# A change to a kernel

A Trainium2 kernel in Tile. Each change is traced through the code before it is run; then its result is given, and at the end why.

## The inputs

From the reference program:

~~~python
D_MODEL = 1024
BATCH = 1
SEQ = 128
DEPTH = 1
DEC_BATCH = 1
DEC_SEQ = 1024
PAST_LEN = 128
GRID_W = 64
HEAD_SIZE = 64
D_RWKV = D_MODEL // 2
N_HEADS_RWKV = D_RWKV // HEAD_SIZE
D_CONV = D_MODEL // 2
CONV_WIDTH = 3
LORA_DECAY = 64
LORA_ICLR = 64
D_FF = 2816
N_DIR = 2
N_MOD = 9
N_NORMS = 6
EPS_RMS = 1e-6
EPS_GN = 64e-5
HALF_STEP = 0.5
D_IN = 4 * D_RWKV + 3 * D_CONV + 2 * D_MODEL
kernel_name = "bidir_rwkv7_shortconv_macaron_prefix_dit_step"
_first_inputs = setup_inputs
_narrow_inputs = setup_inputs
~~~

The reference program's inputs, by name, type and shape:

~~~text
x_prompt: float32 [1, 128, 1024]
x_sample: float32 [1, 1024, 1024]
c: float32 [1, 1024]
state_rwkv: float32 [1, 1, 2, 8, 64, 64]
c_ctx: float32 [1024]
w_mod: float32 [1, 1024, 9216]
b_mod: float32 [1, 9216]
norm_g: float32 [1, 6, 1024]
ffn1_w13: float32 [1, 1024, 5632]
ffn1_w2: float32 [1, 2816, 1024]
ffn2_w13: float32 [1, 1024, 5632]
ffn2_w2: float32 [1, 2816, 1024]
w_in: float32 [1, 1024, 5632]
mu_shift: float32 [1, 2, 2, 1024]
decay_w0: float32 [1, 2, 512]
decay_w1: float32 [1, 2, 1024, 64]
decay_w2: float32 [1, 2, 64, 512]
iclr_a0: float32 [1, 2, 512]
iclr_a1: float32 [1, 2, 1024, 64]
iclr_a2: float32 [1, 2, 64, 512]
k_k: float32 [1, 512]
k_a: float32 [1, 512]
r_k: float32 [1, 8, 64]
gn_gain: float32 [1, 512]
gn_bias: float32 [1, 512]
conv_w: float32 [1, 3, 512]
conv_b: float32 [1, 512]
w_branch_a: float32 [1, 512, 1024]
w_branch_b: float32 [1, 512, 1024]
w_out: float32 [1, 1024, 1024]
~~~

## The kernel

This version passes the check below. Parts that the changes do not touch are left out, as marked.

~~~python
from contextlib import ExitStack
import numpy as np
import concourse.bass as bass
import concourse.tile as tile
from concourse import mybir
from concourse._compat import with_exitstack
F32 = mybir.dt.float32
F32R = mybir.dt.float32r
I32 = mybir.dt.int32
AF = mybir.ActivationFunctionType
ALU = mybir.AluOpType
AX = mybir.AxisListType
PSUM = bass.MemoryType.PSUM
DRAM = bass.MemoryType.DRAM
D = 1024
NCTX = 128
NLAT = 1024
T = NCTX + NLAT
FF = 2816
CDEC = float(np.exp(-0.5))
NT = 3
TW = T // NT
LEAD = 3000
SEGS = [[(0, 128, 0), (128, 384, 1)], [(0, 384, 1)], [(0, 384, 1)]]
C_ID, C_BO, C_MF, C_MB, C_SM, C_SEL, C_ONE, C_E, C_N = 0, 128, 256, 384, 512, 772, 774, 776, 856
# ... lines 26 to 49 left out
def body(ctx: ExitStack, tc: tile.TileContext, I: dict, y_prompt, y_sample, new_state):
    nc = tc.nc
    V, G, S, PE, SP = nc.vector, nc.gpsimd, nc.scalar, nc.tensor, nc.sync
    def pool(stack, name, bufs=1, space=None):
        kw = {} if space is None else {"space": space}
        return stack.enter_context(tc.tile_pool(name=name, bufs=bufs, **kw))
    per = pool(ctx, "per")
# ... lines 57 to 66 left out
        return psp.tile([128, TW], F32, name=name, tag=tag, bufs=1 if tag in ("yy", "oc") else 2)
# ... lines 68 to 71 left out
    ident = cst[:, C_ID:C_ID + 128]
    bones = cst[:, C_BO:C_BO + 128]
    masks = [cst[:, C_MF:C_MF + 128], cst[:, C_MB:C_MB + 128]]
# ... lines 75 to 92 left out
    rkvd = [[dram.tile([128, T], F32, name=f"rkvd{i}_{p}") for p in range(4)] for i in range(3)]
    thd_ = [[[dram.tile([128, T], F32, name=f"thd{d}{i}{p}") for p in range(4)] for i in range(2)] for d in range(2)]
    kkd = [dram.tile([128, T], F32, name=f"kkd{p}") for p in range(4)]
# ... lines 96 to 106 left out
        S.activation(out=hi, in_=src, func=AF.Copy)
        V.tensor_tensor(out=lo, in0=src, in1=hi.bitcast(F32), op=ALU.subtract)
    def load_w(src, nk):
        out = []
        with tc.high_priority(offset=LEAD):
            for k0 in range(0, nk, 4):
                n = min(4, nk - k0)
                st = wp["st"].tile([128, 4, 128], F32, name="wst", tag="wst")
# ... lines 115 to 132 left out
        V.tensor_scalar(out=h, in0=x, scalar1=-0.5, scalar2=None, op0=ALU.mult)
        V.tensor_scalar(out=y.bitcast(I32), in0=x.bitcast(I32), scalar1=1, scalar2=None, op0=ALU.arith_shift_right)
        V.tensor_scalar(out=y.bitcast(I32), in0=y.bitcast(I32), scalar1=-1, scalar2=0x5F3759DF, op0=ALU.mult, op1=ALU.add)
# ... lines 136 to 142 left out
        V.tensor_scalar(out=x, in0=ps[:, :n], scalar1=scale, scalar2=eps, op0=ALU.mult, op1=ALU.add)
        return newton(x, n)
    def compact(sq, n, rhs, nr, scale, eps, tag="sc"):
        ps = psp.tile([128, 16], F32, name="cps", tag=tag, bufs=1 if tag == "oc" else 2)
# ... lines 147 to 150 left out
        ps = psp.tile([128, TW], F32, name="bcps", tag="sc")
# ... lines 152 to 154 left out
        S.activation(out=bc, in_=ps, func=AF.Copy)
# ... lines 156 to 171 left out
    def sq_acc(ssum, src, first, tag="t", eng=G):
# ... lines 173 to 195 left out
    def mod_direct(mp, hc):
        ps = psp.tile([128, 512], F32, name="mps", tag="sq")
        for k0 in range(0, 8, 2):
            st = mp.tile([128, 2, 512], F32, name="wmod", tag="wmod")
# ... lines 200 to 202 left out
        row = mp.tile([2, 512], F32, name="mrow", tag="mst", bufs=3)
        S.activation(out=row, in_=ps[0:2], func=AF.Copy)
        ps = psp.tile([128, 4, 2], F32, name="mpt", tag="sq")
# ... lines 206 to 209 left out
        V.tensor_tensor(out=mod[:, j0:j0 + n], in0=ps, in1=BM[:, j0:j0 + n].unsqueeze(2).to_broadcast([128, n, 2]), op=ALU.add)
    def mod_half(mp, hc):
        acc = [mp.tile([128, 512], F32, name=f"macc{c}", tag=f"macc{c}", bufs=1) for c in range(2)]
        for k in range(8):
            st = mp.tile([128, 512], F32, name="wmod", tag="mst", bufs=3)
# ... lines 215 to 231 left out
    def mod_pre(name, n, jscale):
        t_ = per.tile([128, 8, 2], F32, name="g_" + name)
        V.scalar_tensor_tensor(out=t_, in0=chunk_(jscale), scalar=1.0, in1=ng(n), op0=ALU.add, op1=ALU.mult)
        return t_
    def mod_post(name, n, jgate, f):
        t_ = per.tile([128, 8, 2], F32, name="p_" + name)
        V.scalar_tensor_tensor(out=t_, in0=chunk_(jgate), scalar=f, in1=ng(n), op0=ALU.mult, op1=ALU.mult)
        return t_
    GROUPS = [3] * 6 + [4]
    def ffn(ap_, op_, sp, w13, w2, lead, between, done, each=None):
# ... lines 242 to 244 left out
        for gi, gn in enumerate(GROUPS):
            first, last = gi == 0, gi == len(GROUPS) - 1
            A = {}
# ... lines 248 to 288 left out
    with ExitStack() as ph:
        op_ = pool(ph, "outp", 1)
        sp = pool(ph, "sp", 1)
        with ExitStack() as p0:
            xr_p = pool(p0, "xr", 2)
            mdp = pool(p0, "md", 4)
            X = [[op_.tile([128, TW], F32, name=f"x{k}_{t}", tag=f"o{k}_{t}") for t in range(NT)] for k in range(8)]
            rows = xr_p.tile([16, 128], F32, name="rows0", tag="crow")
# ... lines 297 to 308 left out
            rows = xr_p.tile([128, 128], F32, name="rows2", tag="xrow2", bufs=1)
            r0 = 0
# ... lines 311 to 345 left out
            prenorm(0, [X[k][0] for k in range(8)], bcs[0], g0, chunk_(0))
            for t in (1, 2):
                rs0 = x_third(t)
                prenorm(t, [X[k][t] for k in range(8)], bcast(rs0, sp), g0, chunk_(0))
            ps = psp.tile([128, 128], F32, name="pr2", tag="sc")
            PE.transpose(ps[:, 0:r0], rows[0:r0], ident[0:r0, 0:r0])
            V.tensor_copy(par[:, 128:128 + r0], ps[:, 0:r0])
            for k in range(8):
                for t in range(NT):
                    SP.dma_start(xd[k][t], X[k][t])
# ... lines 356 to 371 left out
    with ExitStack() as ph:
# ... lines 373 to 377 left out
        def rows_of(name, tag, src, k, eng):
            ps = psp.tile([128, 3, 128], F32, name="pfl", tag="sc")
            for i in range(3):
                PE.transpose(ps[:, i], src[:, i * 128:(i + 1) * 128], ident)
            dst = hp.tile([128, 3, 128], F32, name=name, tag=f"{tag}{k}_0")
            if eng is S:
                S.activation(out=dst, in_=ps, func=AF.Copy)
            else:
                V.tensor_copy(dst, ps)
            return dst
        def between(f):
            if f == 1:
                env["p5"] = mod_post("5", 5, 8, 0.5)
        xt, ot = [], []
        def each(m, o):
            a = tmp("of")
            for lo, hi, c in SEGS[2]:
                S.activation(out=a[:, lo:hi], in_=o[:, lo:hi], func=AF.Copy, scale=env["p5"][:, m, c:c + 1])
            ot.append(rows_of("ot", "hl", a, m, V))
# ... lines 397 to 406 stand in the diff
                    x = tmp("xf")
                    SP.dma_start(x, xd[k][2])
                    xt.append(rows_of("xt", "hh", x, k, S))
            postnorm(t, O, ss, env["p5"], False, False, xpool, sp)
            for i in range(3):
                tt = 3 * t + i
                orow = sp.tile([128, D], F32, name="orow", tag="orow", bufs=2)
                for hf in range(2):
                    ps = psp.tile([128, 4, 128], F32, name="pto", tag="sc")
                    for k in range(4):
                        PE.transpose(ps[:, k], O[hf * 4 + k][t][:, i * 128:(i + 1) * 128], ident)
                    S.activation(out=orow[:, hf * 512:(hf + 1) * 512], in_=ps.rearrange("p a b -> p (a b)"), func=AF.Copy)
                SP.dma_start(y_prompt[0] if tt == 0 else y_sample[0, (tt - 1) * 128:tt * 128], orow)
        ffn(ap_, op_, sp, I["ffn2_w13"][0], I["ffn2_w2"][0], [(0, 1), (2,)], between, done, each)
def mixer(nc, tc, pool, env):
    class E:
        pass
    e = E()
    e.__dict__.update(env)
    V, G, S, PE, SP, I = e.V, e.G, e.S, e.PE, e.SP, e.I
    split, load_w, dense, hx, newton, compact = e.split, e.load_w, e.dense, e.hx, e.newton, e.compact
    ident, bones, masks, smask, sel, ones, per = e.ident, e.bones, e.masks, e.smask, e.sel, e.ones, e.per
    unit = e.unit
    rkvd, thd_, kkd, bvd, gd, gad, gbd, yad, cbvd, xd = e.rkvd, e.thd_, e.kkd, e.bvd, e.gd, e.gad, e.gbd, e.yad, e.cbvd, e.xd
    hh, hl = e.hh, e.hl
    dram = e.dram
    def small(name, n):
        return per.tile([128, n], F32, name=name)
    hw0, ha0 = small("hw0", 8), small("ha0", 8)
    V.tensor_scalar(out=hw0, in0=e.W0, scalar1=0.5, scalar2=None, op0=ALU.mult)
    V.tensor_scalar(out=ha0, in0=e.A0, scalar1=0.5, scalar2=None, op0=ALU.mult)
    c1, c0, c02 = small("c1", 4), small("c0", 4), small("c02", 4)
# ... lines 439 to 444 stand in the diff
    cw2, cb2 = small("cw2", 12), small("cb2", 4)
    V.tensor_scalar(out=cw2, in0=e.CW_, scalar1=0.5, scalar2=None, op0=ALU.mult)
    V.tensor_scalar(out=cb2, in0=e.CB_, scalar1=0.5, scalar2=None, op0=ALU.mult)
    w_in = I["w_in"][0]
    NI = 18
    nd = [dram.tile([2, 16, 1024], F32, name=f"nd{i}") for i in range(NI)]
    xdd = [dram.tile([2, 16, 1024], F32, name=f"xdd{i}") for i in range(NI)]
    with ExitStack() as ph:
        st = pool(ph, "scan_static")
        sc = pool(ph, "scan", 1)
        s2 = pool(ph, "scan2", 2)
        q2 = pool(ph, "q2", 2)
        q1 = pool(ph, "q1", 1)
        ps_, tmp = e.psp, e.tmp
        SG = st.tile([128, 4, 65], F32, name="sg")
# ... lines 460 to 470 stand in the diff
            return lst[(cnt[key] - 1) % len(lst)]
        def proj(col, evac, ts=range(NT)):
            w = load_w(w_in[:, col:col + 128], 8)
            for t in ts:
                ps = ps_.tile([128, TW], F32, name="pj", tag="mm")
                dense(ps, w, 8, hx(t))
                evac(t, ps)
        def to_dram(dst, func=AF.Copy, mk=None, **kw):
            def f(t, ps):
                o = mk() if mk else tmp("fso", tag="s")
                S.activation(out=o, in_=ps, func=func, **kw)
                SP.dma_start(dst[:, t * TW:(t + 1) * TW], o)
            return f
        def job_rkv(p, parts=(range(NT),)):
            for ts in parts:
                for i in range(3):
                    proj(i * 512 + p * 128, to_dram(rkvd[i][p]), ts)
        def job_g(p):
            proj(1536 + p * 128, to_dram(gd[p], AF.Tanh, scale=0.5))
        def job_gate(m):
            proj(3584 + m * 128, to_dram(gad[m], AF.Tanh, scale=0.5))
            proj(3584 + 1024 + m * 128, to_dram(gbd[m], AF.Tanh, scale=0.5))
        def job_conv(j):
            u_ = {}
            def ev_cc(t, ps):
                u_[t] = tmp("ccs")
                S.activation(out=u_[t], in_=ps, func=AF.Copy)
            def ev_xc(t, ps):
# ... lines 499 to 501 left out
                S.activation(out=c, in_=u, func=AF.Identity, scale=cw2[:, 4 + j:5 + j], bias=cb2[:, j:j + 1])
                segs = [(0, 1, 128), (128, 4, 64)] if t == 0 else [(0, 6, 64)]
                for o, n, w_ in segs:
                    uu = u[:, o:o + n * w_].rearrange("p (n w) -> p n w", w=w_)
                    cc = c[:, o:o + n * w_].rearrange("p (n w) -> p n w", w=w_)
                    V.scalar_tensor_tensor(out=cc[:, :, 1:], in0=uu[:, :, :w_ - 1], scalar=cw2[:, j:j + 1], in1=cc[:, :, 1:], op0=ALU.mult, op1=ALU.add)
                    V.scalar_tensor_tensor(out=cc[:, :, :w_ - 1], in0=uu[:, :, 1:], scalar=cw2[:, 8 + j:9 + j], in1=cc[:, :, :w_ - 1], op0=ALU.mult, op1=ALU.add)
                u_[t] = c
            def ev_cb(t, ps):
                o = tmp("fso", tag="s")
                V.tensor_tensor(out=o, in0=u_[t], in1=ps, op=ALU.mult)
                SP.dma_start(cbvd[j][:, t * TW:(t + 1) * TW], o)
# ... lines 514 to 516 left out
        def job_lora(d):
            w = s2.tile([128, 8, 128], F32, name="lw", tag="AB0")
            SP.dma_start(w[:, :, 0:64], I["decay_w1"][0, d].rearrange("(k p) m -> p k m", p=128))
            SP.dma_start(w[:, :, 64:128], I["iclr_a1"][0, d].rearrange("(k p) m -> p k m", p=128))
            wb32 = s2.tile([128, 8, 128], F32, name="lwb", tag="AB0")
# ... lines 522 to 524 left out
            wa32 = s2.tile([128, 8, 128], F32, name="lwa", tag="AB1")
            V.tensor_tensor(out=wa32, in0=w, in1=wb32, op=ALU.subtract)
            def parts(src, p0, t0, p1, t1):
                hi, lo = (p0.tile([128, 8, 128], F32R, name="lph", tag=t0), p1.tile([128, 8, 128], F32R, name="lpl", tag=t1))
                split(hi, lo, src)
                return [(hi[:, k], lo[:, k]) for k in range(8)]
            wa = parts(wa32, s2, "S0", s2, "S0")
            wb = parts(wb32, s2, "S1", s2, "S1")
            w2s = s2.tile([128, 8, 128], F32, name="lw2", tag="AB1")
            G.memset(w2s, 0.0)
            SP.dma_start(w2s[0:64, 0:4], I["decay_w2"][0, d].rearrange("r (k m) -> r k m", m=128))
            SP.dma_start(w2s[64:128, 4:8], I["iclr_a2"][0, d].rearrange("r (k m) -> r k m", m=128))
            w2 = parts(w2s, sc, "un", sc, "lm")
            zs = YL
            for t in range(NT):
                ps = ps_.tile([128, TW], F32, name="lz", tag="sc")
                dense(ps, wb, 8, hx(t))
                S.activation(out=zs[:, t * TW:(t + 1) * TW], in_=ps, func=AF.Copy)
            for t in range(NT):
                ps = ps_.tile([128, TW], F32, name="lz", tag="sc")
                dense(ps, wa, 8, hx(t))
                z = tmp("lzs")
                S.activation(out=z, in_=ps, func=AF.Copy)
                for o0, s0, n in shifted(t, d):
                    V.tensor_tensor(out=z[:, o0:o0 + n], in0=z[:, o0:o0 + n], in1=zs[:, s0:s0 + n], op=ALU.add)
# ... lines 550 to 553 left out
                for i in range(2):
                    for p in range(4):
                        ps2 = ps_.tile([128, TW], F32, name="lo2", tag="sq")
                        dense(ps2, [w2[i * 4 + p]], 1, [(zh, zl)])
                        to_dram(thd_[d][i][p], AF.Tanh, mk=lambda: q2.tile([128, 512], F32, name="lfo", tag="bk")[:, :TW], scale=0.5, bias=(hw0, ha0)[i][:, d * 4 + p:d * 4 + p + 1])(t, ps2)
        def shifted(t, d):
            out = []
            for s0, s1 in ((0, NCTX), (NCTX, T)):
                a, b = max(t * TW, s0), min((t + 1) * TW, s1)
                if a >= b:
                    continue
                if d == 0:
                    a = max(a, s0 + 1)
                else:
                    b = min(b, s1 - 1)
                out.append((a - t * TW, a - 1 if d == 0 else a + 1, b - a))
            return out
        def bload(src, t0, n, tag):
            a = q2.tile([128, 256], F32, name=tag, tag=tag)[:, :n]
            SP.dma_start(a, src[:, t0:t0 + n])
            return a
        def stage_a(p, t0, n, zv, z0):
# ... lines 576 to 587 stand in the diff
            S.activation(out=a, in_=k, func=AF.Square, scale=e.KK_[:, p:p + 1])
            rs = compact(a, nt, sel, 2, 1.0, 1e-12, "oc")
            rb = q1.tile([128, 2, 2, 64], F32, name="rb", tag="o2")
            V.tensor_copy(rb[:, :nt], rs.rearrange("p (i h) -> p i h", h=2).unsqueeze(3).to_broadcast([128, nt, 2, 64]))
            ps = ps_.tile([128, 256], F32, name="kkb", tag="oc", bufs=1)[:, :n]
            for i in range(nt):
                PE.transpose(ps[:, i * 128:(i + 1) * 128], rb[:, i].rearrange("p h k -> p (h k)"), ident)
# ... lines 595 to 604 stand in the diff
            G.tensor_tensor(out=b, in0=b, in1=k, op=ALU.mult)
            V.scalar_tensor_tensor(out=b, in0=r, scalar=rk4[:, p:p + 1], in1=b, op0=ALU.mult, op1=ALU.mult)
# ... lines 607 to 613 stand in the diff
            a = q1.tile([128, 256], F32, name=tag, tag=tag)[:, :n]
            SP.dma_start(a, src[:, t0:t0 + n])
            return a
        def zblock(p, b):
            return ZV[b + 1] if b in (1, 2) else ZV[(p % 2) * 4 + (b == 3)]
        def prepare(p, b):
            stage_a(p, NCTX + b * 256, 256, zblock(p, b), 0)
        def operands(p, d, b, A, it):
            stage_b(p, d, NCTX + b * 256, 256, A, 0, it)
        def stage_b(p, d, t0, n, A, s0, it):
# ... lines 624 to 632 stand in the diff
            L = q1.tile([128, 4, 65], F32, name="fl", tag="fl")[:, :nb]
            fl = "p s t -> p (s t)"
            V.tensor_tensor_scan(out=L.rearrange(fl), data0=smask[:, :nb * 65], data1=sg.rearrange(fl), initial=0.0, op0=ALU.mult, op1=ALU.add)
            Fd = q1.tile([128, 4, 65], F32, name="ff", tag="ff")[:, :nb]
            Gd = q1.tile([128, 4, 65], F32, name="gg", tag="gg")[:, :nb]
            S.activation(out=Fd, in_=L, func=AF.Exp, scale=-CDEC)
            S.activation(out=Gd, in_=L, func=AF.Exp, scale=CDEC)
            if d == 0:
# ... lines 641 to 672 stand in the diff
            ps = t_.ap[0][0]
            return bass.AP(tensor=t_.tensor, offset=t_.offset + r * ps, ap=[[4 * ps, 32], [1, n]])
        def solve(A, it):
            un = sc.tile([128, 1152], F32, name="un", tag="un")
            for r in range(4):
                (SP, S)[r % 2].dma_start(lanes(un, r, 1024), nd[it].rearrange("d u x -> (d u) x"))
            Lm = sc.tile([128, 1024], F32, name="lm", tag="lm")
            V.tensor_copy(Lm[0:64].rearrange("p (i j) -> p j i", j=32), un[0:64, 0:1024].rearrange("p (a b) -> p a b", b=32))
            S.activation(out=Lm[64:128], in_=un[64:128, 0:1024], func=AF.Copy)
            V.memset(ap_(Lm, 0, [(33, 32)]), 1.0)
            X8 = sc.tile([128, 320], F32, name="x8", tag="x8")
            S.activation(out=X8.rearrange("p (b x) -> p b x", b=4), in_=unit.unsqueeze(1).to_broadcast([128, 4, 80]), func=AF.Copy)
            RR = sc.tile([128, 48], F32, name="rr", tag="rr")
            def dot(out, a, b, dims):
                n = int(np.prod(dims))
                pv = ap_(un, 0, [(n // int(np.prod(dims[:k + 1])), dims[k]) for k in range(3)])
                V.tensor_tensor(out=pv, in0=a, in1=b, op=ALU.mult)
                V.tensor_reduce(out=out, in_=pv, axis=AX.X, op=ALU.add)
            for m in range(1, 8):
                dot(ap_(X8, m, [(80, 4), (8, 10)]), ap_(Lm, 32 * m, [(264, 4), (0, 10), (1, m + 1)]), ap_(X8, 0, [(80, 4), (8, 10), (1, m + 1)]), (4, 10, m + 1))
            V.tensor_copy(ap_(YS, 0, [(72, 4), (32, 2), (1, 8)]), ap_(X8, 64, [(80, 4), (8, 2), (1, 8)]))
            for B in range(1, 4):
                n, w = 2 * B, 8 * B
                dot(ap_(RR, 0, [(8, n), (1, 8)]), ap_(Lm, 32 * w, [(0, n), (32, 8), (1, w)]), ap_(YS, 0, [(32, n), (0, 8), (1, w)]), (n, 8, w))
                dot(ap_(YS, w, [(32, n), (1, 8)]), ap_(X8, 80 * B, [(0, n), (1, 8), (8, 8)]), ap_(RR, 0, [(8, n), (0, 8), (1, 8)]), (n, 8, 8))
# ... lines 698 to 784 stand in the diff
            tg = oload(gd[p], t0, n, "ok")
            ps = ps_.tile([128, 256], F32, name="gm", tag="oc", bufs=1)[:, :n]
            PE.matmul(ps, bones, y, start=True, stop=True)
            yc = q1.tile([128, 256], F32, name="yc_", tag="o1")[:, :n]
            V.scalar_tensor_tensor(out=yc, in0=ps, scalar=-1.0 / 64, in1=y, op0=ALU.mult, op1=ALU.add)
            a = q1.tile([128, 256], F32, name="ysq", tag="o2")[:, :n]
            S.activation(out=a, in_=yc, func=AF.Square)
            rs = compact(a, nt, sel, 2, 1.0 / 64, 64e-5, "oc")
            rb = q1.tile([128, 2, 2, 64], F32, name="rb2", tag="o3")
            V.tensor_copy(rb[:, :nt], rs.rearrange("p (i h) -> p i h", h=2).unsqueeze(3).to_broadcast([128, nt, 2, 64]))
            ps = ps_.tile([128, 256], F32, name="gv", tag="oc", bufs=1)[:, :n]
            for i in range(nt):
                PE.transpose(ps[:, i * 128:(i + 1) * 128], rb[:, i].rearrange("p h k -> p (h k)"), ident)
            V.tensor_tensor(out=yc, in0=yc, in1=ps, op=ALU.mult)
            V.scalar_tensor_tensor(out=yc, in0=yc, scalar=gg4[:, p:p + 1], in1=bv, op0=ALU.mult, op1=ALU.add)
            o = q1.tile([128, 256], F32, name="yo", tag="o4")[:, :n]
            V.scalar_tensor_tensor(out=o, in0=tg, scalar=1.0, in1=yc, op0=ALU.add, op1=ALU.mult)
            SP.dma_start(yad[p][:, t0:t0 + n], o)
# ... lines 803 to 836 stand in the diff
                        c = i if d == 0 else 1 - i
# ... lines 838 to 852 stand in the diff
            job_lora(0)
            job_lora(1)
        items = [(p, q) for p in range(4) for q in range(4)] + [(4, 0), (4, 1)]
        fill = {0: [(job_rkv, 1), (job_g, 0)], 1: [(job_rkv, 2), (job_conv, 0)], 2: [(job_rkv, 3), (job_g, 1)],
                3: [(job_g, 2), (job_conv, 1)], 4: [(job_g, 3), (job_conv, 2)], 5: [(job_conv, 3), (job_gate, 0)],
                6: [(job_gate, 1)], 7: [(job_gate, 2)], 8: [(job_gate, 3)], 9: [(job_gate, 4)]}
        late = (5, 6, 7)
        A = {}
        def front(i):
            p, q = items[i]
            A[i] = item_bufs()
            if p < 4:
                operands(p, 0, q, A[i], i)
                operands(p, 1, 3 - q, A[i], i)
            else:
                for pp in range(2):
                    for d in range(2):
                        stage_b(2 * q + pp, d, 0, 128, A[i], 2 * pp, i)
        def ahead(i):
# ... lines 872 to 874 left out
            if p == 4:
                for pp in range(2):
                    stage_a(2 * q + pp, 0, 128, ZV[q], 2 * pp)
            elif q == 0:
                prepare(p, 0)
                prepare(p, 3)
            elif q == 1:
# ... lines 882 to 889 left out
        with chain():
            front(0)
            solve(A[0], 0)
        with beside():
            ahead(1)
        for i, (p, q) in enumerate(items):
            with chain():
                if i + 1 < NI:
                    front(i + 1)
                if p < 4:
                    seq_latent(p, q, A[i], A.get(i + 1) if q < 3 else None)
                else:
                    seq_ctx(q, A[i])
                if i + 1 < NI:
                    solve(A[i + 1], i + 1)
# ... lines 905 to 919 left out
        for nm, src in (("a", yad), ("b", cbvd)):
# ... lines 921 to 985 left out
~~~

## The check

Each version is built for the chip and then run in the instruction-level simulator with its race detector on. The run must end, and the outputs must be finite and agree with the reference within bounds. A version can fail by a data race, a semaphore race, a deadlock, NaN or inf, wrong values, a read of memory that it has not written, or a refusal by the build. The simulator fills memory that was never written with NaN and refuses most reads of bytes that still belong to an earlier tile. Tile gives a tile its slot at its first write; tiles of one tag take their slots in the order in which the code first writes them, while other ready work may be reordered; a deadlock over slots is found when the kernel is built.

## Change 1, to the kernel above

~~~diff
--- before.py
+++ after.py
@@ -397,10 +397,15 @@
         def done(t, O, ss):
             if t == 2:
                 rs = compact(ss, 3, ones, 1, 1.0 / D, 1e-6)
-                for k in range(8):
+                for k in (5, 0, 6, 1, 2, 7, 3, 4):
                     for i in range(3):
-                        V.scalar_tensor_tensor(out=ot[k][:, i], in0=ot[k][:, i], scalar=rs[:, i:i + 1], in1=xt[k][:, i], op0=ALU.mult, op1=ALU.add)
-                    (SP, S)[k % 2].dma_start(y_sample[0, 640:1024, k * 128:(k + 1) * 128].rearrange("(i p) m -> p i m", p=128), ot[k])
+                        if k < 5:
+                            V.scalar_tensor_tensor(out=ot[k][:, i], in0=ot[k][:, i], scalar=rs[:, i:i + 1], in1=xt[k][:, i], op0=ALU.mult, op1=ALU.add)
+                        else:
+                            S.activation(out=ot[k][:, i], in_=ot[k][:, i], func=AF.Copy, scale=rs[:, i:i + 1])
+                    if k >= 5:
+                        G.tensor_tensor(out=ot[k], in0=ot[k], in1=xt[k], op=ALU.add)
+                    SP.dma_start(y_sample[0, 640:1024, k * 128:(k + 1) * 128].rearrange("(i p) m -> p i m", p=128), ot[k])
                 return
             if t == 0:
                 for k in range(8):
@@ -439,6 +444,13 @@
     V.tensor_scalar(out=c1, in0=e.KA_, scalar1=0.5, scalar2=None, op0=ALU.mult)
     V.tensor_scalar(out=c0, in0=e.KA_, scalar1=-0.5, scalar2=1.0, op0=ALU.mult, op1=ALU.add)
     V.tensor_scalar(out=c02, in0=c0, scalar1=2.0, scalar2=None, op0=ALU.mult)
+    fa2, fb2 = ([small(f"{n}{x}", 4) for x in range(2)] for n in ("fa", "fb"))
+    for x in range(2):
+        V.memset(fa2[x], -0.5)
+        V.memset(fb2[x], -0.5)
+        kr = slice(64 - 64 * x, 128 - 64 * x)
+        V.tensor_copy(fa2[x][kr], c1[kr])
+        V.tensor_copy(fb2[x][kr], c0[kr])
     rk4, gg4, gb4 = small("rk4", 4), small("gg4", 4), small("gb4", 4)
     for dst, src in ((rk4, e.RK_), (gg4, e.GG_), (gb4, e.GB_)):
         V.tensor_scalar(out=dst, in0=src, scalar1=0.25, scalar2=None, op0=ALU.mult)
@@ -460,11 +472,11 @@
         YS = st.tile([128, 256], F32, name="ys")
         YL = st.tile([128, T], F32, name="yl")
         ZV = [st.tile([128, 4, 128], F32, name=f"zv{i}") for i in range(6)]
-        RZ = [st.tile([128, 128], F32, name=f"rz{i}") for i in range(2)]
         UB = [st.tile([128, 128], F32, name=f"ub{i}") for i in range(5)]
         G.memset(SG[:, :, 0:1], 0.0)
-        for t_ in ZV + RZ + UB + [YS]:
+        for t_ in UB + [YS]:
             G.memset(t_, 0.0)
+        HR = [slice(0, 64), slice(64, 128)]
         cnt = {"u": 0}
         def rot(lst, key):
             cnt[key] += 1
@@ -576,12 +588,7 @@
             nt, nb = n // 128, n // 64
             r = oload(rkvd[0][p], t0, n, "or")
             k = oload(rkvd[1][p], t0, n, "ok")
-            v = q1.tile([128, 320], F32, name="lv", tag="lv")
-            if t0 == 0:
-                SP.dma_start(v[:, 0:64], rkvd[2][p][:, 0:64])
-                SP.dma_start(v[:, 64:64 + n], rkvd[2][p][:, 0:n])
-            else:
-                SP.dma_start(v[:, 0:64 + n], rkvd[2][p][:, t0 - 64:t0 + n])
+            v = oload(rkvd[2][p], t0, n, "lv")
             ti0 = oload(thd_[0][1][p], t0, n, "od")
             ti1 = oload(thd_[1][1][p], t0, n, "oi")
             a = q1.tile([128, 256], F32, name="sa", tag="o1")[:, :n]
@@ -595,10 +602,13 @@
             kk = q1.tile([128, 256], F32, name="kkn", tag="o3")[:, :n]
             V.scalar_tensor_tensor(out=kk, in0=k, scalar=e.KK_[:, p:p + 1], in1=ps, op0=ALU.mult, op1=ALU.mult)
             SP.dma_start(kkd[p][:, t0:t0 + n], kk)
-            ps = ps_.tile([128, 4, 128], F32, name="vt", tag="oc", bufs=1)
+            ps = ps_.tile([128, 4, 64], F32, name="vt", tag="oc", bufs=1)
             for i in range(nb):
-                PE.transpose(ps[:, i], v[:, i * 64:i * 64 + 128], ident)
-            S.activation(out=zv[64:128, z0:z0 + nb], in_=ps[64:128, 0:nb], func=AF.Copy)
+                for h in range(2):
+                    hr, kr = HR[h], HR[1 - h]
+                    PE.matmul(ps[kr, i], v[hr, i * 64:i * 64 + 64], ident[hr, hr], start=True, stop=True)
+            for h in range(2):
+                S.activation(out=zv[HR[1 - h], z0:z0 + nb, HR[h]], in_=ps[HR[1 - h], 0:nb], func=AF.Copy)
             b = q1.tile([128, 256], F32, name="sb", tag="o4")[:, :n]
             G.tensor_tensor(out=b, in0=ti0, in1=ti1, op=ALU.add)
             V.tensor_scalar(out=b, in0=b, scalar1=c1[:, p:p + 1], scalar2=c02[:, p:p + 1], op0=ALU.mult, op1=ALU.add)
@@ -607,7 +617,7 @@
             ps = ps_.tile([128, 256], F32, name="bon", tag="oc", bufs=1)[:, :n]
             PE.matmul(ps, bones, b, start=True, stop=True)
             o = q1.tile([128, 256], F32, name="bvo", tag="o1")[:, :n]
-            V.tensor_tensor(out=o, in0=v[:, 64:64 + n], in1=ps, op=ALU.mult)
+            V.tensor_tensor(out=o, in0=v, in1=ps, op=ALU.mult)
             S.activation(out=o, in_=o, func=AF.Identity, bias=gb4[:, p:p + 1])
             SP.dma_start(bvd[p][:, t0:t0 + n], o)
         def oload(src, t0, n, tag):
@@ -624,9 +634,12 @@
             nb = n // 64
             td = bload(thd_[d][0][p], t0, n, "ld")
             r = bload(rkvd[0][p], t0, n, "lr")
-            k = bload(rkvd[1][p], t0, n, "lk")
             ti = bload(thd_[d][1][p], t0, n, "li")
-            kk = bload(kkd[p], t0, n, "lkk")
+            kw = q2.tile([128, 2, 256], F32, name="lkw", tag="lkw")[:, :, :n]
+            for h in range(2):
+                hr = slice(64 * h, 64 * h + 64)
+                SP.dma_start(kw[hr, h], kkd[p][hr, t0:t0 + n])
+                SP.dma_start(kw[hr, 1 - h], rkvd[1][p][hr, t0:t0 + n])
             c3 = "p (s t) -> p s t"
             sg = SG[:, :nb]
             V.tensor_scalar(out=sg[:, :, 1:65], in0=td.rearrange(c3, t=64), scalar1=0.5, scalar2=0.5, op0=ALU.mult, op1=ALU.add)
@@ -641,32 +654,36 @@
                 fa, fr, fb = Fd[:, :, 0:64], Fd[:, :, 1:65], Gd[:, :, 1:65]
             else:
                 fa, fr, fb = Gd[:, :, 1:65], Gd[:, :, 0:64], Fd[:, :, 0:64]
-            AR, BT, FT, Sb = A["AR"][d], A["BT"][d], A["FT"][d], A["S"][d]
-            G.tensor_copy(FT[:, s0:s0 + nb], Fd[:, :, 64])
-            V.tensor_tensor(out=AR[:, s0:s0 + nb, 0:64], in0=kk.rearrange(c3, t=64), in1=fa, op=ALU.mult)
-            V.tensor_tensor(out=AR[:, s0:s0 + nb, 64:128], in0=r.rearrange(c3, t=64), in1=fr, op=ALU.mult)
-            BK = q2.tile([128, 4, 128], F32, name="bk", tag="bk")[:, :nb]
-            a = q1.tile([128, 256], F32, name="kka", tag="kka")[:, :n]
-            V.scalar_tensor_tensor(out=a, in0=ti, scalar=1.0, in1=kk, op0=ALU.add, op1=ALU.mult)
-            V.scalar_tensor_tensor(out=BK[:, :, 0:64], in0=a.rearrange(c3, t=64), scalar=-0.5, in1=fb, op0=ALU.mult, op1=ALU.mult)
-            b = q1.tile([128, 256], F32, name="kd", tag="kka")[:, :n]
-            V.tensor_scalar(out=b, in0=ti, scalar1=c1[:, p:p + 1], scalar2=c0[:, p:p + 1], op0=ALU.mult, op1=ALU.add)
-            V.tensor_tensor(out=b, in0=b, in1=k, op=ALU.mult)
-            V.tensor_tensor(out=BK[:, :, 64:128], in0=b.rearrange(c3, t=64), in1=fb, op=ALU.mult)
+            E, TT, BT, FT = A["E"][d], A["T"][d], A["BT"][d], A["FT"][d]
+            S.activation(out=FT[:, s0:s0 + nb], in_=Fd[:, :, 64], func=AF.Copy)
+            BK = q2.tile([128, 4, 2, 64], F32, name="bk", tag="bk")[:, :nb]
+            X = q1.tile([128, 2, 256], F32, name="kka", tag="kka")[:, :, :n]
+            for x in range(2):
+                V.tensor_scalar(out=X[:, x], in0=ti, scalar1=fa2[x][:, p:p + 1], scalar2=fb2[x][:, p:p + 1], op0=ALU.mult, op1=ALU.add)
+            V.tensor_tensor(out=X, in0=X, in1=kw, op=ALU.mult)
+            V.tensor_tensor(out=BK, in0=X.rearrange("p x (s t) -> p s x t", t=64), in1=fb.unsqueeze(2).to_broadcast([128, nb, 2, 64]), op=ALU.mult)
+            for h in range(2):
+                hr = slice(64 * h, 64 * h + 64)
+                V.tensor_tensor(out=E[hr, s0:s0 + nb, h, 0:64], in0=kw[hr, h].rearrange(c3, t=64), in1=fa[hr], op=ALU.mult)
+                V.tensor_tensor(out=E[hr, s0:s0 + nb, h, 64:128], in0=r[hr].rearrange(c3, t=64), in1=fr[hr], op=ALU.mult)
+            mk = masks[d].unsqueeze(1).to_broadcast([128, nb, 128])
             for h in range(2):
                 ps = ps_.tile([128, 4, 128], F32, name="scr", tag="sc")
-                hr = slice(64 * h, 64 * h + 64)
+                hr, kr = slice(64 * h, 64 * h + 64), slice(64 - 64 * h, 128 - 64 * h)
                 for i in range(nb):
-                    PE.matmul(ps[:, i], BK[hr, i], AR[hr, s0 + i], start=True, stop=True)
-                V.tensor_tensor(out=Sb[:, s0:s0 + nb, h], in0=ps[:, :nb], in1=masks[d].unsqueeze(1).to_broadcast([128, nb, 128]), op=ALU.mult)
-            ndv = nd[it].rearrange("d (s h b) (i j) -> d b i (s h) j", s=4, h=2, i=32)
-            for b_ in range(2):
-                cr = slice(32 * b_, 32 * b_ + 32)
-                SP.dma_start(ndv[d, b_, :, s0 * 2:(s0 + nb) * 2], Sb[cr, s0:s0 + nb, :, cr].rearrange("p s h t -> p (s h) t"))
+                    PE.matmul(ps[:, i], BK[hr, i].rearrange("p x t -> p (x t)"), E[hr, s0 + i, h], start=True, stop=True)
+                V.tensor_tensor(out=TT[hr, s0:s0 + nb], in0=ps[hr, :nb], in1=mk[hr], op=ALU.mult)
+                V.tensor_tensor(out=E[kr, s0:s0 + nb, h], in0=ps[kr, :nb], in1=mk[kr], op=ALU.mult)
+            ndv = nd[it].rearrange("d (s h b) (i j) -> d b h i s j", s=4, h=2, i=32)
+            for h in range(2):
+                for b_ in range(2):
+                    SP.dma_start(ndv[d, b_, h, :, s0:s0 + nb], TT[quad(h, b_), s0:s0 + nb, 32 * b_:32 * b_ + 32])
             ps = ps_.tile([128, 4, 128], F32, name="bkt", tag="sc")
             for i in range(nb):
-                PE.transpose(ps[:, i], BK[:, i], ident)
+                PE.transpose(ps[:, i], BK[:, i].rearrange("p x t -> p (x t)"), ident)
             S.activation(out=BT[:, s0:s0 + nb], in_=ps[:, :nb], func=AF.Copy)
+        def quad(h, b):
+            return slice(64 * h + 32 * b, 64 * h + 32 * b + 32)
         def ap_(t_, off, dims):
             return bass.AP(tensor=t_.tensor, offset=t_.offset + off, ap=[list(t_.ap[0])] + [list(x) for x in dims])
         def lanes(t_, r, n):
@@ -698,87 +715,101 @@
             for r in range(4):
                 (SP, S)[r % 2].dma_start(xdd[it].rearrange("d u (b r x) -> (d u) b r x", b=4, r=4)[:, :, r],
                                          lanes(YS, r, 256).rearrange("p (b x) -> p b x", b=4))
-            xv = xdd[it].rearrange("d (s h b) (i j) -> d b i (s h) j", s=4, h=2, i=32)
-            S0, S1 = A["S"]
-            def blk(Sb, r, c):
-                return Sb[32 * r:32 * r + 32, :, :, 32 * c:32 * c + 32].rearrange("p s h t -> p (s h) t")
-            TB, PBs = ([un[0:64, o + 256 * d:o + 256 * d + 256].rearrange("p (u t) -> p u t", t=32) for d in range(2)] for o in (0, 512))
-            SP.dma_start(blk(S0, 0, 0), xv[0, 0])
-            S.dma_start(TB[1][32:64], xv[1, 1])
-            SP.dma_start(TB[1][0:32], xv[1, 0])
-            S.dma_start(blk(S0, 1, 1), xv[0, 1])
-            ps = ps_.tile([128, 8, 32], F32, name="trx", tag="sq")
-            for u in range(8):
-                PE.transpose(ps[0:32, u], blk(S0, 0, 0)[:, u], ident[0:32, 0:32])
-            S.activation(out=TB[0][0:32], in_=ps[0:32], func=AF.Copy)
-            for b_ in range(2):
-                cr = slice(32 * b_, 32 * b_ + 32)
-                ps = ps_.tile([128, 8, 32], F32, name="trx", tag="sq")
-                for u in range(8):
-                    PE.matmul(ps[cr, u], TB[1][cr, u], ident[cr, cr], start=True, stop=True)
-                if b_:
-                    V.tensor_copy(blk(S1, b_, b_), ps[cr])
+            xv = xdd[it].rearrange("d (s h b) (i j) -> d b h i s j", s=4, h=2, i=32)
+            T0, T1 = A["T"]
+            def blk(t_, h, r, c):
+                return t_[quad(h, r), :, 32 * c:32 * c + 32]
+            TB, PB = ([un[:, o + 128 * d:o + 128 * d + 128].rearrange("p (s t) -> p s t", t=32) for d in range(2)] for o in (0, 256))
+            PB = PB[0]
+            for h in range(2):
+                (SP, S)[h].dma_start(blk(T0, h, 0, 0), xv[0, 0, h])
+                (SP, S)[h].dma_start(TB[1][quad(h, 1)], xv[1, 1, h])
+                (SP, S)[h].dma_start(TB[1][quad(h, 0)], xv[1, 0, h])
+                (SP, S)[h].dma_start(blk(T0, h, 1, 1), xv[0, 1, h])
+            ps = ps_.tile([128, 2, 4, 32], F32, name="trx", tag="sq")
+            for s in range(4):
+                for h in range(2):
+                    q = quad(h, 0)
+                    PE.matmul(ps[q, 0, s], blk(T0, h, 0, 0)[:, s], ident[q, q], start=True, stop=True)
+            S.activation(out=TB[0][quad(0, 0)], in_=ps[quad(0, 0), 0], func=AF.Copy)
+            V.tensor_copy(TB[0][quad(1, 0)], ps[quad(1, 0), 0])
+            for s in range(4):
+                for h in range(2):
+                    for b_ in (1, 0):
+                        q = quad(h, b_)
+                        PE.matmul(ps[q, 1, s], TB[1][q, s], ident[q, q], start=True, stop=True)
+            for b_ in (0, 1):
+                S.activation(out=blk(T1, 0, b_, b_), in_=ps[quad(0, b_), 1], func=AF.Copy)
+                V.tensor_copy(blk(T1, 1, b_, b_), ps[quad(1, b_), 1])
+            ps = ps_.tile([128, 4, 32], F32, name="l64", tag="sq")
+            order = [(d, h, d, 1 - d) for d in range(2) for h in range(2)]
+            for s in range(4):
+                for d, h, b0, b1 in order:
+                    PE.matmul(ps[quad(h, b1), s], blk(A["T"][d], h, b0, b1)[:, s], TB[d][quad(h, b0), s], start=True, stop=True)
+            S.activation(out=PB, in_=ps, func=AF.Copy)
+            ps2 = ps_.tile([128, 4, 32], F32, name="l64b", tag="sq")
+            for s in range(4):
+                for d, h, b0, b1 in order:
+                    PE.matmul(ps2[quad(h, b0), s], PB[quad(h, b1), s], blk(A["T"][d], h, b1, b1)[:, s], start=True, stop=True)
+            for d, h, b0, b1 in order:
+                if h:
+                    V.tensor_copy(blk(A["T"][d], h, b0, b1), ps2[quad(h, b0)])
                 else:
-                    S.activation(out=blk(S1, b_, b_), in_=ps[cr], func=AF.Copy)
-            for d in range(2):
-                b0, b1 = (0, 1) if d == 0 else (1, 0)
-                r0, r1 = slice(32 * b0, 32 * b0 + 32), slice(32 * b1, 32 * b1 + 32)
-                Sb = A["S"][d]
-                ps = ps_.tile([128, 8, 32], F32, name="l64", tag="sq")
-                for u in range(8):
-                    PE.matmul(ps[r1, u], Sb[r0, u // 2, u % 2, r1], TB[d][r0, u], start=True, stop=True)
-                PB = PBs[d]
-                S.activation(out=PB[r1], in_=ps[r1], func=AF.Copy)
-                ps2 = ps_.tile([128, 8, 32], F32, name="l64b", tag="sq")
-                for u in range(8):
-                    PE.matmul(ps2[r0, u], PB[r1, u], Sb[r1, u // 2, u % 2, r1], start=True, stop=True)
-                V.tensor_copy(blk(Sb, b0, b1), ps2[r0])
-        def step(d, A, s, zv, zs, U, Ff, ydst, first):
-            Sb, AR, BT = A["S"][d], A["AR"][d], A["BT"][d]
-            sq = ps_.tile([128, 512], F32, name="sq", tag="sq")
-            if U is not None:
-                PE.matmul(sq[0:64, 0:128], AR[:, s, 0:64], U, start=True, stop=False)
+                    S.activation(out=blk(A["T"][d], h, b0, b1), in_=ps2[quad(h, b0)], func=AF.Copy)
+        def cell(w, s, h):
+            return w[HR[h], s, HR[h]]
+        def put(w, s):
+            return [cell(w, s, h) for h in range(2)]
+        def spare():
+            u = rot(UB, "u")
+            return [u[HR[h], HR[h]] for h in range(2)], u
+        def move(src, dst):
+            S.activation(out=dst[0], in_=src[0], func=AF.Copy)
+            V.tensor_copy(dst[1], src[1])
+        def step(d, A, s, w, U, Ff, ydst, first, dst):
+            E, TT, BT = A["E"][d], A["T"][d], A["BT"][d]
+            sq = ps_.tile([128, 192], F32, name="sq", tag="sq")
+            yp = ps_.tile([128, 64], F32, name="yp", tag="yy", bufs=1)
+            rows = [slice(0, 128)] * 2 if U else HR[::-1]
+            W = [w[:, s, HR[h]] for h in range(2)]
             for h in range(2):
-                PE.matmul(sq[0:64, 64 * h:64 * h + 64], Sb[:, s, h, 0:64], zv[:, zs, 64 * h:64 * h + 64], start=(U is None and h == 0), stop=(h == 1))
-            rz = RZ[d]
-            S.activation(out=rz[0:64], in_=sq[0:64, 0:128], func=AF.Copy)
+                PE.matmul(sq[HR[h], 0:64], E[rows[h], s, h, 0:64], W[h][rows[h]], start=True, stop=True)
+            if U and dst:
+                for h in range(2):
+                    if Ff is None:
+                        S.activation(out=dst[h], in_=W[h][HR[h]], func=AF.Copy)
+                    else:
+                        S.activation(out=dst[h], in_=W[h][HR[h]], func=AF.Copy, scale=Ff[HR[h]])
+            rz = q2.tile([128, 64], F32, name="rz", tag=f"rz{d}")
+            S.activation(out=rz, in_=sq[:, 0:64], func=AF.Copy)
             for h in range(2):
-                PE.matmul(sq[0:64, 128 + 64 * h:192 + 64 * h], Sb[:, s, h, 0:64], rz[:, 64 * h:64 * h + 64], start=(h == 0), stop=(h == 1))
-            Z = q2.tile([128, 128], F32, name="z", tag=f"z{d}")
-            G.tensor_copy(Z[64:128], zv[64:128, zs])
-            V.tensor_copy(Z[0:64], sq[0:64, 128:256])
+                PE.matmul(yp[HR[h]], W[h][rows[h]], E[rows[h], s, h, 64:128], start=True, stop=False)
             for h in range(2):
-                PE.matmul(sq[64 * h:64 * h + 64, 256:320], BT[:, s, 64 * h:64 * h + 64], Z[:, 64 * h:64 * h + 64], start=True, stop=True)
-            Un = rot(UB, "u")
-            if U is not None and Ff is not None:
-                UF = q2.tile([128, 128], F32, name="uf", tag="uf")
-                S.activation(out=UF, in_=U, func=AF.Copy, scale=Ff)
-            else:
-                UF = U
+                PE.matmul(sq[HR[h], 64:128], TT[HR[h], s, 0:64], rz[HR[h]], start=True, stop=True)
             for h in range(2):
-                hr = slice(64 * h, 64 * h + 64)
-                dl = sq[hr, 256:320]
-                if UF is None:
-                    V.tensor_scalar(out=Un[hr, hr], in0=dl, scalar1=Ff[hr], scalar2=None, op0=ALU.mult)
-                elif Ff is None:
-                    V.tensor_tensor(out=Un[hr, hr], in0=dl, in1=UF[hr, hr], op=ALU.add)
-                else:
-                    V.scalar_tensor_tensor(out=Un[hr, hr], in0=dl, scalar=Ff[hr], in1=UF[hr, hr], op0=ALU.mult, op1=ALU.add)
-            yp = ps_.tile([128, 64], F32, name="yp", tag="yy", bufs=1)
-            if U is not None:
-                PE.matmul(yp, U, AR[:, s, 64:128], start=True, stop=False)
+                V.tensor_copy(W[h][HR[h]], sq[HR[h], 64:128])
+            if dst:
+                for h in range(2):
+                    PE.matmul(sq[HR[h], 128:192], BT[:, s, HR[h]], W[h], start=True, stop=True)
+                for h in range(2):
+                    dl = sq[HR[h], 128:192]
+                    if not U:
+                        V.tensor_scalar(out=dst[h], in0=dl, scalar1=Ff[HR[h]], scalar2=None, op0=ALU.mult)
+                    elif Ff is None:
+                        V.tensor_tensor(out=dst[h], in0=dl, in1=dst[h], op=ALU.add)
+                    else:
+                        V.scalar_tensor_tensor(out=dst[h], in0=dl, scalar=Ff[HR[h]], in1=dst[h], op0=ALU.mult, op1=ALU.add)
             for h in range(2):
-                PE.matmul(yp[64 * h:64 * h + 64], Z[:, 64 * h:64 * h + 64], Sb[:, s, h, 64:128], start=(U is None), stop=True)
+                PE.matmul(yp[HR[h]], W[h][HR[h]], TT[HR[h], s, 64:128], start=False, stop=True)
             if first:
                 S.activation(out=ydst, in_=yp, func=AF.Copy)
             else:
                 V.tensor_tensor(out=ydst, in0=ydst, in1=yp, op=ALU.add)
-            return Un
         def item_bufs():
             ab = [s2.tile([128, 2, 4, 128], F32, name=f"ab{d}", tag=f"AB{d}") for d in range(2)]
-            return {"AR": [t_[:, 0] for t_ in ab], "BT": [t_[:, 1] for t_ in ab],
+            return {"T": [t_[:, 0] for t_ in ab], "BT": [t_[:, 1] for t_ in ab],
                     "FT": [s2.tile([128, 4], F32, name=f"ft{d}", tag=f"FT{d}") for d in range(2)],
-                    "S": [s2.tile([128, 4, 2, 128], F32, name=f"s{d}", tag=f"S{d}") for d in range(2)]}
+                    "E": [s2.tile([128, 4, 2, 128], F32, name=f"e{d}", tag=f"S{d}") for d in range(2)]}
         def finish(p, t0, n, y):
             nt = n // 128
             bv = oload(bvd[p], t0, n, "or")
@@ -803,34 +834,44 @@
         def init_state(p, A):
             stt = q1.tile([128, 2, 64], F32, name="sti", tag="sti")
             SP.dma_start(stt, I["state_rwkv"][0, 0, :, 2 * p:2 * p + 2].rearrange("d h v k -> (h v) d k"))
-            U = []
             for d in range(2):
                 ps = ps_.tile([128, 64], F32, name="u0", tag="sq")
                 for h in range(2):
-                    PE.matmul(ps[64 * h:64 * h + 64], stt[:, d], ident[:, 64 * h:64 * h + 64], start=True, stop=True)
-                u = rot(UB, "u")
+                    PE.matmul(ps[HR[h]], stt[:, d], ident[:, HR[h]], start=True, stop=True)
+                u = put(zblock(p, 3 * d), 3 * d)
                 for h in range(2):
-                    hr = slice(64 * h, 64 * h + 64)
                     if d == 0:
-                        V.tensor_copy(u[hr, hr], ps[hr])
+                        V.tensor_copy(u[h], ps[HR[h]])
                     else:
-                        V.tensor_scalar(out=u[hr, hr], in0=ps[hr], scalar1=A["FT"][1][hr, 3:4], scalar2=None, op0=ALU.mult)
-                U.append(u)
-            return U
+                        V.tensor_scalar(out=u[h], in0=ps[HR[h]], scalar1=A["FT"][1][HR[h], 3:4], scalar2=None, op0=ALU.mult)
         state = {}
         def seq_latent(p, q, A, nxt):
+            blocks = [zblock(p, q), zblock(p, 3 - q)]
             if q == 0:
-                state["U"] = init_state(p, A)
-            U = state["U"]
+                init_state(p, A)
+            if q == 2:
+                for d in range(2):
+                    move(state[d], put(blocks[d], 3 * d))
             for i in range(4):
-                c = 4 * q + i
-                U[0] = step(0, A, i, zblock(p, q), i, U[0], A["FT"][0][:, i:i + 1], YL[:, c * 64:(c + 1) * 64], q < 2)
-                s = 3 - i
-                c = 4 * (3 - q) + s
-                Ff = A["FT"][1][:, s - 1:s] if s else (nxt["FT"][1][:, 3:4] if nxt else None)
-                U[1] = step(1, A, s, zblock(p, 3 - q), s, U[1], Ff, YL[:, c * 64:(c + 1) * 64], q < 2)
+                for d in range(2):
+                    s = (i, 3 - i)[d]
+                    b = (q, 3 - q)[d]
+                    c = 4 * b + s
+                    if d == 0:
+                        Ff = A["FT"][0][:, i:i + 1]
+                    else:
+                        Ff = A["FT"][1][:, s - 1:s] if s else (nxt["FT"][1][:, 3:4] if nxt else None)
+                    if i < 3:
+                        dst = put(blocks[d], (i + 1, s - 1)[d])
+                    elif q == 3:
+                        dst = None
+                    elif q == 1:
+                        dst = state[d] = spare()[0]
+                    else:
+                        dst = put(zblock(p, (b + 1, b - 1)[d]), 3 * d)
+                    step(d, A, s, blocks[d], True, Ff, YL[:, c * 64:(c + 1) * 64], q < 2, dst)
         def seq_ctx(q, A):
-            U = [[None, None], [None, None]]
+            U = {}
             for i in range(2):
                 for pp in range(2):
                     for d in range(2):
@@ -838,15 +879,17 @@
                         s = 2 * pp + c
                         Ff = A["FT"][0][:, s:s + 1] if d == 0 else (A["FT"][1][:, s - 1:s] if c == 1 else None)
                         y0 = (2 * q + pp) * 128 + c * 64
-                        U[pp][d] = step(d, A, s, ZV[q], s, U[pp][d], Ff, YL[:, y0:y0 + 64], i == 0)
+                        if i:
+                            move(U[pp, d][0], put(ZV[q], s))
+                        U[pp, d] = spare()
+                        step(d, A, s, ZV[q], i > 0, Ff, YL[:, y0:y0 + 64], i == 0, U[pp, d][0])
             for pp in range(2):
                 for d in range(2):
                     ps = ps_.tile([128, 128], F32, name="sf", tag="sq")
-                    PE.transpose(ps, U[pp][d], ident)
+                    PE.transpose(ps, U[pp, d][1], ident)
                     o = q1.tile([128, 64], F32, name="sfo", tag="sti")
                     for h in range(2):
-                        hr = slice(64 * h, 64 * h + 64)
-                        V.tensor_copy(o[hr], ps[hr, hr])
+                        V.tensor_copy(o[HR[h]], ps[HR[h], HR[h]])
                     SP.dma_start(e.new_state[0, 0, d, 4 * q + 2 * pp:4 * q + 2 * pp + 2].rearrange("h v k -> (h v) k"), o)
         job_rkv(0, ((0, 1), (2,)))
         with tc.high_priority(offset=20000):
~~~

### Trace

1. Hunks in order.
- `done`, t == 2: `k` reordered; k ≥ 5 uses a ScalarE scale and a GpSimd add; all stores on SP.
- `fa2`, `fb2`: four new `[128,4]` tiles in `per`.
- `RZ` removed; `ZV` dropped from the memset list; `HR` added.
- `stage_a`: `v` via `oload` (tag `lv`); `vt` is `[128,4,64]`, tag `oc`, filled by matmuls `ps[kr, i]` from `v[hr]`; `zv` written in quarters.
- `stage_b` loads: `kw` `[128,2,256]`, tag `lkw`.
- `stage_b` compute: `E`, `TT`, `BK` `[128,4,2,64]`, `X`; `scr` per `h`; four `nd` stores.
- `solve` tail: `trx`, `l64`, `l64b` (tag `sq`) written through `quad(h, b)`.
- `step`: `sq` `[128,192]`, `yp` (tag `yy`), `rz` in `q2`; state kept in `ZV` cells.
- `init_state`, `seq_latent`, `seq_ctx`: `put`, `move`, `spare`.

2. `done`. ScalarE computes `ot*rs`, then `G.tensor_tensor` adds `xt`: the same value as the fused op. `ot` and `xt` come from `hp`, an SBUF pool written by copies out of PSUM, so GpSimd has legal operands. The order `(5,0,6,1,2,7,3,4)` covers 0 to 7 once.

3. `fa2`, `fb2`. x=0 gives `kr = 64:128`, x=1 gives `0:64`; the memset fills the rest with -0.5. For partitions 0:64, `kw[hr,0]` is kk and `X[:,0] = -0.5*ti - 0.5`, matching the old `(ti+1)*kk*-0.5`; `X[:,1] = c1*ti + c0` meets k. For 64:128 the two swap, as do `kw[hr,h]` and `kw[hr,1-h]`. All four quarters of `kw` are loaded.

4. `vt` in `stage_a`, n=256, nb=4. The tile holds 4×64×4 = 1024 bytes per partition, one bank.
- i=0, h=0: `v[0:64]`, `ident[0:64,0:64]`, so rows 0:64; output `ps[64:128,0]`, quadrants 2,3.
- i=0, h=1: rows 64:128; output `ps[0:64,0]`, quadrants 0,1.
- i=1..3 repeat this at column offsets 64, 128, 192.
Question: do two row tiles write one bank × quadrant? Rows 0:64 always land in quadrants 2,3 and rows 64:128 in 0,1, so never the same quadrant. They do share the bank. The Trainium skill, "PSUM — Partial Sum Buffer", quotes the vendor's guide that different row tiles cannot use one bank at once and that software must synchronise them; the measured error there is for the same bank × quadrant. Tile gives two TensorE instructions queue order only. This remains a possible conflict at bank level, not at quadrant level.

5. `stage_b` matmuls. Each `h` takes its own `scr` tile, and all `nb` matmuls in it use rows `hr`: one row tile per bank. `E[hr,…,h]` is written by the two products and `E[kr,…,h]` by the masked copy, so `E` is complete; `TT[hr]` for both h completes `TT`. The evacuations read one PSUM input and `mk` at the same partitions. `bkt` is full-height transposes.

6. `trx` in `solve`: `[128,2,4,32]`, 1024 bytes, one bank. First loop: rows `quad(h,0)` = 0:32 and 64:96, outputs in the same partitions. Second loop: rows `q` to output `q` for q = 32:64, 0:32, 96:128, 64:96. Each quadrant has a single row tile throughout; only the bank is shared, as in step 4. The ScalarE and VectorE reads are of one tensor, which Tile serialises by bank. A tile at partition 96 is among the positions 0/32/64/96 that the Trainium skill, "TensorE: Matmul & The Clock Gate", allows.

7. `l64`: `[128,4,32]`, 512 bytes, one bank. `order` = (0,0,0,1), (0,1,0,1), (1,0,1,0), (1,1,1,0).
- rows 0:32 → out 32:64; rows 64:96 → 96:128; rows 32:64 → 0:32; rows 96:128 → 64:96.
All 128 partitions are written for s=0..3, so `S.activation(out=PB, in_=ps)` reads only written bytes. `TB[0]` is read only at `quad(h,0)` and `TB[1]` at `quad(h,1)`, both filled. In `l64b` the mapping reverses, again one row tile per quadrant. Both directions share `PB` in disjoint quadrants.

8. `step` with `U` true (first met at item 0, q=0). `sq` is 768 bytes, one bank.
- `sq[HR[h],0:64]`: rows 0:128. `W[h]` is `w[:, s, HR[h]]`: the cell `[HR[h], HR[h]]` from `init_state` (s=0 of block 0, s=3 of block 3) and `[HR[1-h], HR[h]]` from `stage_a`. Both halves are written, so the dropped memset exposes nothing here.
- `sq[HR[h],64:128]` reads `rz`, which ScalarE makes from `sq[:,0:64]`, so it waits for the full-height pair through a semaphore. Rows `HR[h]` → out `HR[h]`.
- `sq[…,128:192]` reads `W[h]` after `V.tensor_copy(W[h][HR[h]], …)`; that copy orders it behind both 64-row matmuls' bank reads.
- `yp`: `start=True` per half clears only its own two quadrants, so the groups do not disturb each other. The closing matmuls, rows `HR[h]`, read `W[h][HR[h]]` after the VectorE copy, which itself waits for the opening `yp` matmuls that read `W`. So the change of row tile inside a quadrant has a semaphore between.

9. Cells over trips. For i<3 `dst` is the next slot of the same block. q=0, i=3: d=0 goes to `zblock(p,1)` = `ZV[2]` slot 0, d=1 to `ZV[3]` slot 3. q=1, i=3: blocks swap, so `spare()` holds the state and `move` places it at q=2 into `ZV[3]` slot 0 and `ZV[2]` slot 3. q=2, i=3: into blocks 3 and 0, slots 0 and 3. q=3, i=3: `dst` is None and nothing reads `Ff`. `stage_a` writes only off-diagonal quarters, so a later `prepare` leaves cells intact. The lines preparing blocks 1 and 2 are left out.

10. `seq_ctx`. i=0: `rows = HR[::-1]`, reading only the `stage_a` quarters; `Ff` is set for both d (d=1 has c=1). `yp[HR[h]]` opens from rows `HR[1-h]` and closes from rows `HR[h]`, ordered by the same VectorE copy. `spare` rotates over 5 buffers: uses 0–3, then 4,0,1,2; each is taken after `move` has read it, since `U[0,0]` is moved before buffer 0 is reused. Off-diagonals stay at the memset zero for `PE.transpose`.

11. Space: `lkw` replaces `lk` and `lkk` at equal bytes, `kka` grows 1 KiB, `RZ`, `z`, `uf` go. No PSUM tile exceeds a bank.

12. Weighing. The values, writes before reads and operands close. The open item is the back-to-back matmuls from different row tiles into one PSUM tile with only queue order: `vt` first (`prepare` of item 0), then `trx`, `l64`, `l64b`, `sq`, `yp`. They never share a quadrant, but Tile's own rule for safety is one PSUM tile per row tile, which the kept `scr` loop follows and these lines do not. Matmuls of different row tiles of one tiling mode can run concurrently, so for `vt` the sharing is likely present on every schedule. The forecast is a PSUM bank conflict, first at `PE.matmul(ps[kr, i], v[hr, …], ident[hr, hr])`; a pass follows if conflicts count only per quadrant.

Verdict before the run: it fails with a data race (chance of passing: 42 in 100).

### Result

The version failed with a data race.

~~~text
PsumBankConflict: PSUM bank conflict (core 0): PE WRITE(yp_22481) and the earlier PE WRITE(yp_22481) both use PSUM bank 4, partitions 0-31, and nothing orders them: the earlier instruction is PE instruction #11612 and engine PE is only synchronized with PE instructions through #11611. PSUM collision: two Tensor Engine matmuls from different row tiles (stationary operands at SBUF partitions 64 and 0, tiling mode 64x64) write the same PSUM bank quadrant (partitions 0-63 and 0-63) without ordering. The PE array runs different row tiles of one tiling mode concurrently; on trn2 this is NRT error 1004 (PSUM_COLLISION) at 4 or more fp32 columns per matmul and silently wrong sums at 1-2 columns.
Prior Instruction I-22486 :  PE Matmult wait:S[Activation_49]>=1683 out=[dt.float32@yp_22481_set:[[64, 64], [1, 64]]] in=[dt.float32@e1_21609_set+65856:[[1024, 64], [1, 64]], dt.float32@zv0_9202_set+32896:[[512, 64], [1, 64]]] start_tensor_calc=True stop_tensor_calc=False tile_size=(64, 64) tile_position=(64, 0) 
Current Instruction I-22496 :  PE Matmult out=[dt.float32@yp_22481_set:[[64, 64], [1, 64]]] in=[dt.float32@ab1_21605_set+192:[[1024, 64], [1, 64]], dt.float32@zv0_9202_set+128:[[512, 64], [1, 64]]] start_tensor_calc=False stop_tensor_calc=True tile_size=(64, 64) tile_position=(0, 0)  update:S[PE_49]+=3
~~~

## Trying a fix

The message names two matmuls into `yp`, partitions 0-63: the prior opens it from SBUF partition 64, the current closes it from partition 0. That is `step` with `U` false, in `seq_ctx` at i=0, where `rows = HR[::-1]`. There the opening reads only `W[h][HR[1-h]]`, while `V.tensor_copy` writes `W[h][HR[h]]`. So that copy, contrary to step 10, need not wait for the opening. `yp` has one slot, so the opening can likely issue behind the `sq[HR[h], 64:128]` pair: it is #11612, and the copy's wait covers PE only through #11611. A repair can put a semaphore between opening and closing. Full-height openings over a zeroed diagonal cell supply it, as in steps with state. The `sq` opening takes the same form; its successor already waits through `rz`.

~~~diff
--- before.py
+++ after.py
@@ -771,8 +771,10 @@
             sq = ps_.tile([128, 192], F32, name="sq", tag="sq")
             yp = ps_.tile([128, 64], F32, name="yp", tag="yy", bufs=1)
-            rows = [slice(0, 128)] * 2 if U else HR[::-1]
             W = [w[:, s, HR[h]] for h in range(2)]
+            if not U:
+                for h in range(2):
+                    V.memset(W[h][HR[h]], 0.0)
             for h in range(2):
-                PE.matmul(sq[HR[h], 0:64], E[rows[h], s, h, 0:64], W[h][rows[h]], start=True, stop=True)
+                PE.matmul(sq[HR[h], 0:64], E[:, s, h, 0:64], W[h], start=True, stop=True)
             if U and dst:
                 for h in range(2):
@@ -784,5 +786,5 @@
             S.activation(out=rz, in_=sq[:, 0:64], func=AF.Copy)
             for h in range(2):
-                PE.matmul(yp[HR[h]], W[h][rows[h]], E[rows[h], s, h, 64:128], start=True, stop=False)
+                PE.matmul(yp[HR[h]], W[h], E[:, s, h, 64:128], start=True, stop=False)
             for h in range(2):
                 PE.matmul(sq[HR[h], 64:128], TT[HR[h], s, 0:64], rz[HR[h]], start=True, stop=True)
~~~

Each opening now reads the diagonal cell that `V.tensor_copy` overwrites, so the copy waits for it and the closing matmul waits for the copy, whatever order the scheduler takes. The zero cell adds nothing to the sums, since `E` is fully written and should be finite. No tile or slot is added. The remaining risk is a second fault in later code, such as the context hand-over or `done`, that the first stop hid; a pass is more likely. Chance of passing: 80 in 100.

The patched version passed the check.

The pass shows that with full-height openings over a zeroed cell the two `yp` matmuls are not reported in the simulator; the patched version was not run on a chip. This cures the fault. It gives up the half-height openings and, for the first context steps, the dropped zeroing: two memsets per such step, and openings that wait for them. The `sq` opening was already ordered through `rz`, and no run tested the patch without its change to that line.

## Why change 1 failed

The deciding rule is in the Trainium skill, "PSUM — Partial Sum Buffer": two TensorE writes from different row tiles of one tiling mode into one bank and quadrant need synchronising by software. Tile gives them queue order only. Before the change every matmul into `yp` was full height, so there was one row tile. A chip would be harmed where the two overlap (not run): the page reports error 1004 from 4 fp32 columns.

The trace in hindsight. Right outcome, wrong first place: step 12 expected the conflict at `vt`, which the patched version keeps, as it keeps `trx`, `l64` and `l64b`. Cross-quadrant bank sharing passes the simulator; the chip is not run.

Step 10, "ordered by the same VectorE copy", is false for the steps without state, as the message shows.

Step 10, "uses 0–3, then 4,0,1,2", is false: eight latent `spare()` calls come first, so q=0 uses 3,4,0,1, then 2,3,4,0. Its conclusion holds.

Step 12, "They never share a quadrant", is false: without state, rows 64:128 and 0:64 both write `yp` partitions 0-63. Its "a pass follows if conflicts count only per quadrant" falls with it: the message counts by bank quadrant, and the version still fails.

Step 8, "both 64-row matmuls' bank reads", is false in its wording: TensorE only writes PSUM, so the copy orders the later matmul behind their bank writes.

Step 9 rested on left-out `prepare` lines.

To carry over. Where a branch narrows a matmul's operand rows, list for that branch which row tiles write each PSUM bank quadrant. Then recheck that the instruction relied on for ordering still overlaps the narrowed operand.
